# A change to a kernel

A Trainium2 kernel in raw Bass. Each change is traced through the code before it is run; then its result is given, and at the end why.

## The inputs

From the reference program:

~~~python
D_MODEL = 2048
BATCH = 1
SEQ = 256
DEPTH = 1
CONV_CH = 1024
CONV_K = 31
N_HEADS = 8
QK_NOPE = 128
QK_ROPE = 64
V_HEAD = 128
QK_HEAD = QK_NOPE + QK_ROPE
Q_LORA = 768
KV_LORA = 512
ATTN_CH = N_HEADS * V_HEAD
MIX_WIDTH = CONV_CH + ATTN_CH
IN_COLS = 2 * CONV_CH + Q_LORA + KV_LORA + QK_ROPE
ROPE_THETA = 10000.0
Q_BLOCK = 128
D_FF = ((8 * D_MODEL // 3 + 255) // 256) * 256
EPS = 1e-6
POOL_WIDTH = D_MODEL // 2
POOL_WINDOWS = (2, 4, 8, 16)
POOL_GROUP = POOL_WIDTH // len(POOL_WINDOWS)
LRU_WIDTH = D_MODEL // 2
LRU_HEADS = 8
LRU_HEAD_DIM = LRU_WIDTH // LRU_HEADS
CONV_WIDTH = 4
LRU_C = 8.0
MIX_WIDTH_2 = POOL_WIDTH + LRU_WIDTH
IN_PROJ_WIDTH = POOL_WIDTH + 2 * LRU_WIDTH
PEER_HEADS = 8
PEER_N_KEYS = 128
PEER_N_EXPERTS = PEER_N_KEYS * PEER_N_KEYS
PEER_D_KEY = 256
PEER_HALF = PEER_D_KEY // 2
PEER_TOPK = 16
PEER_CHUNK = 128
_drawn_inputs = setup_inputs
def setup_inputs(seed=0):
    out = dict(first_inputs(seed))
    for name, value in second_inputs(seed + 1).items():
        if name != "x":
            out[name + "_2"] = value
    return out
def setup_inputs(seed=0):
    import zlib
    import numpy as np
    out = dict(_drawn_inputs(seed))
    spreads = {}
    factors = {'conv_ln_b': 3.154,
     'norm1_g_2': 3.928,
     'pool_b_2': 7.617,
     'pool_scale_2': 18.987,
     'conv_b_2': 12.506,
     'gate_a_b_2': 64.0,
     'gate_x_b_2': 50.406,
     'norm2_g_2': 30.272,
     'norm_f_g_2': 7.851}
    for name, (base, spread) in spreads.items():
        noise = np.random.default_rng([zlib.crc32(name.encode()), seed]).standard_normal(out[name].shape)
        drawn = base * np.exp(spread * noise) if base else spread * noise
        out[name] = __import__('jax').numpy.asarray(drawn.astype(out[name].dtype))
    for name, factor in factors.items():
        out[name] = (out[name] * factor).astype(out[name].dtype)
    return out
~~~

## The kernel

This version passes the check below. Parts that the changes do not touch are left out, as marked.

~~~python
from contextlib import ExitStack
import numpy as np
import concourse.bass as bass
from concourse import mybir
ALU = mybir.AluOpType
ACT = mybir.ActivationFunctionType
AX = mybir.AxisListType
F32 = mybir.dt.float32
F32R = mybir.dt.float32r
I32 = mybir.dt.int32
U32 = mybir.dt.uint32
P = 128
S = 256
TT = S // P
D = 2048
DT = D // P
# ... lines 17 to 26 left out
EPS = 1e-6
# ... lines 28 to 34 left out
PH = 8
NKEY = 128
TOPK = 16
HSLOTS = TT * TOPK
SLOTS = PH * HSLOTS
# ... lines 40 to 65 stand in the diff
UNIT = 2048
KU = 8
CG = 256
HCH = 16
CHUNKS = [(c, min(HCH, FT - c)) for c in range(0, FT, HCH)]
def unit_plan():
    seq = [("in1", 26, True), ("kraw", 1, False), ("uq", HEADS, False), ("ukv", HEADS // 2, False), ("out1", 16, True)]
# ... lines 73 to 79 stand in the diff
        unit[name], piece[name], plain[name] = len(free), n_piece, n_plain
        for _ in range(n):
            loads.append({"kraw": 2, "uq": 4}.get(name, 1) + (loads[-RING] if len(loads) >= RING else 0))
# ... lines 83 to 89 left out
UNIT0, PIECE0, PLAIN0, FREE, LOADS = unit_plan()
# ... lines 91 to 105 left out
def param_columns():
    at, col = {}, 0
    for tile in PARAM_TILES:
        for name, rows in tile:
# ... lines 110 to 112 left out
def build(nc, A, out):
    PC, NPARAM = param_columns()
    n_param_dmas = sum(len(t) for t in PARAM_TILES)
    with ExitStack() as ctx:
        def sem(name):
            return ctx.enter_context(nc.semaphore(name))
        base = -(-nc.sbuf_base // 64) * 64
        place = {}
        at = base
# ... lines 122 to 125 left out
        def sb(name, region, start, shape, dt=F32):
            return nc.alloc_sbuf_tensor_at(name, shape, dt, offset=place[region] + 4 * start)
        raw = sb("raw", "raw", 0, [P, RING, UNIT])
        whi = sb("whi", "whi", 0, [P, 4, KU, P], F32R)
        wlo = sb("wlo", "wlo", 0, [P, 4, KU, P], F32R)
        xhi = sb("xhi", "xhi", 0, [P, DT, S], F32R)
        xlo = sb("xlo", "xlo", 0, [P, DT, S], F32R)
        res = sb("res", "res", 0, [P, DT, S])
        tmp = sb("tmp", "tmp", 0, [P, DT, S])
        mix = sb("mix", "mix", 0, [P, DT, S])
        r_at = [0]
        def keep(name, shape, dt=F32):
            n = int(np.prod(shape[1:]))
            t = sb(name, "rest", r_at[0], shape, dt)
# ... lines 140 to 143 left out
        ident = keep("ident", [P, P])
# ... lines 145 to 151 left out
        small = keep("small", [P, 64])
        x_stat = keep("x_stat", [P, 6])
        halfpi = keep("halfpi", [P, 1])
        iota16 = keep("iota16", [P, TOPK])
# ... lines 156 to 161 stand in the diff
        prow = sb("prow", "tmp", 0, [P, len(PARAM_TILES), P])
        xin = sb("xin", "mix", 0, [P, TT, D])
        xn = sb("xn", "arena", 0, [P, TT, D])
        xsq = sb("xsq", "xlo", 0, [P, TT, D])
# ... lines 166 to 190 left out
        win = sb("win", "arena", 8344, [P, WMAX + S])
        win2 = sb("win2", "arena", 8616, [P, WMAX + S])
        edge = sb("edge", "arena", 8888, [P, len(POOL_WINDOWS), WMAX])
        p_d = tmp[:, 0:8, :]
# ... lines 195 to 208 stand in the diff
        cand = sb("cand", "spare", 256, [P, TOPK * TOPK])
        cand2 = sb("cand2", "spare", 512, [P, TOPK * TOPK])
        top_v = sb("top_v", "spare", 768, [P, 2, TOPK])
# ... lines 212 to 215 left out
        cposi = sb("cposi", "spare", 896, [P, 2, TOPK], I32)
        cposf = sb("cposf", "spare", 928, [P, 2, TOPK])
        pl_all = ctx.enter_context(nc.psum_tensor("pl", [P, 2048], F32))
# ... lines 219 to 225 stand in the diff
        pos_in = sem("pos_in")
        slot_full = [sem(f"slot_full{n}") for n in range(RING)]
        w_hi = sem("w_hi")
        w_lo = sem("w_lo")
        piece_used = sem("piece_used")
        plain_used = sem("plain_used")
# ... lines 232 to 271 left out
        o_done = sem("o_done")
        o_ready = sem("o_ready")
        gate_scaled = sem("gate_scaled")
# ... lines 275 to 282 stand in the diff
        out1_ready = sem("out1_ready")
        res1_ready = sem("res1_ready")
        silu_ready = sem("silu_ready")
# ... lines 286 to 304 left out
        out2_ready = sem("out2_ready")
        tok_T = sem("tok_T")
        tok_r = sem("tok_r")
        key_T = sem("key_T")
        key_ready = sem("key_ready")
        wq_ready = sem("wq_ready")
        sc_done = sem("sc_done")
        sc_ready = sem("sc_ready")
        sel_max = sem("sel_max")
        sel_exp = sem("sel_exp")
        sel_ready = sem("sel_ready")
# ... lines 316 to 322 stand in the diff
        fin_sq = sem("fin_sq")
        fin_inv = sem("fin_inv")
        fin_rstd = sem("fin_rstd")
        fin_out = sem("fin_out")
        stored = sem("stored")
        dve_step = sem("dve_step")
        const_step = sem("const_step")
        def landed(unit):
            return 16 * LOADS[unit]
# ... lines 332 to 335 left out
        def two_tiles(a, g, i=None):
            return a[:, 2 * g:2 * g + 2, :] if i is None else a[:, bass.ds(i * 4 + 2 * g, 2), :]
# ... lines 338 to 341 left out
        def plain(unit, *shape):
            n = int(np.prod(shape))
            v = raw[:, unit % RING, 0:n]
            if len(shape) == 2:
                return v.rearrange("p (a b) -> p a b", a=shape[0])
            return v.rearrange("p (a b c) -> p a b c", a=shape[0], b=shape[1])
        IN1_COLS = [c for j in range(4) for c in (j * CG, CONV_CH + j * CG)] + [2 * CONV_CH + j * CG for j in range(5)]
        IN2_COLS = [CONV_CH + j * CG for j in range(4)] + [j * CG for j in range(4)] + [2 * CONV_CH + j * CG for j in range(4)]
        def in2_unit(g):
            name, first = ("in2a", 0) if g < 8 else ("in2b", 8) if g < 11 else ("in2c", 11)
# ... lines 352 to 354 left out
        def _(sp):
            for t in range(TT):
                sp.dma_start(xin[:, t, :], A["x"][0, t * P:(t + 1) * P, :]).then_inc(x_in[t], 16)
            def slot_free(unit, i=None, step=0):
                if unit < RING:
                    return
                split, count = FREE[unit - RING]
# ... lines 362 to 371 left out
            def group(unit, w, cols):
                for half in range(2):
                    slot_free(unit + half)
                    split_unit(unit + half, block_of(w, half * KU, KU, cols))
            def groups(unit, n, parts, halves_first=False):
                for m in range(4):
                    j, half = (m % 2, m // 2) if halves_first else (m // 2, m % 2)
                    w, cols, step, k0, k = parts[j]
                    slot_free(unit + m)
                    split_unit(unit + m, block_of(w, k0 + half * k, k, cols), k)
                with sp.Fori(1, n) as i:
                    for j, (w, cols, step, k0, k) in enumerate(parts):
                        for half in range(2):
                            u = unit + 2 * j + half
                            slot_free(u + RING, i, 8)
                            src = w[0, (k0 + half * k) * P:(k0 + (half + 1) * k) * P, bass.ds(i * step + cols, CG)]
                            split_unit(u, src.rearrange("(k p) c -> p k c", p=P), k)
# ... lines 389 to 413 left out
            for m in range(HEADS):
# ... lines 415 to 417 left out
                for a in range(2):
                    for at, c, m in ((a * NOPE, 0, NOPE), (2 * NOPE + a * ROPE, NOPE, ROPE)):
                        src = block_of(A["w_uq"], half * QLT // 2, QLT // 2, (2 * n + a) * QK + c, m)
                        sp.dma_start(w[:, :, at:at + m], src).then_inc(slot_full[u % RING], 16)
            for n in range(HEADS // 2):
# ... lines 423 to 425 left out
                sp.dma_start(plain(u, KVT, c), block_of(A["w_ukv"], 0, KVT, n * c, c)).then_inc(slot_full[u % RING], 16)
# ... lines 427 to 436 left out
            for n, w in enumerate(("gate_a_w_2", "gate_x_w_2")):
                u = UNIT0["gates"] + n
                slot_free(u)
                sp.dma_start(plain(u, 8, P), A[w][0].rearrange("h p c -> p h c")).then_inc(slot_full[u % RING], 16)
            for n in range(8, 12):
                if n == 11:
                    u = UNIT0["pool"]
                    slot_free(u)
# ... lines 445 to 466 stand in the diff
            def link(ins):
                steps[0] += 1
                ins.then_inc(const_step, 1)
                pool.wait_ge(const_step, steps[0])
# ... lines 471 to 495 left out
            for m, name in enumerate(WIDE):
# ... lines 497 to 502 left out
                nc.gpsimd.tensor_tensor(sq_sum[:], a, b, ALU.add).then_inc(sq_added, 1)
                pool.wait_ge(sq_added, 7 * m + 1)
                with pool.Fori(1, 4) as i:
                    for j in range(2):
                        pool.wait_ge(norm_sq, i * 2 + (n + j + 1))
                        pool.sem_inc(pool_step, 1)
                        a = sq_r[:, j] if sq is None else two_tiles(sq, j, i)
                        nc.gpsimd.tensor_tensor(sq_sum[:], sq_sum[:], a, ALU.add).then_inc(sq_added, 1)
                        pool.wait_ge(sq_added, i * 2 + (7 * m + j))
                        pool.sem_inc(pool_step, 1)
                if name in POOL_LO:
                    u, n = UNIT0[POOL_LO[name]], PIECE0[POOL_LO[name]]
                    for q in range(4):
                        w = raw[:, (u + q // 2) % RING, 0:KU * CG].rearrange("p (k f c) -> p k f c", k=KU, f=2)
                        pool.wait_ge(w_hi, n + q + 1)
# ... lines 518 to 532 stand in the diff
                    .then_inc(row_full[b], 16)
        @block.tensor
        def _(pe):
            mm = nc.tensor.matmul
# ... lines 537 to 542 left out
            for n in range(8):
# ... lines 544 to 547 left out
                x_tiles(xin, t, f4, pg[n % 3]).then_inc(x_T, 1)
            pe.wait_ge(par_in, 16 * n_param_dmas)
            for t, tile in enumerate(PARAM_TILES):
                rows = sum(r for _, r in tile)
# ... lines 552 to 569 left out
            def wide_total(name):
                n = NI[name]
                pe.wait_ge(norm_inv, n)
                pe.wait_ge(sq_added, 7 * (WIDE.index(name) + 1))
                mm(pnorm, ones[:], sq_sum[:, 0, :], start=True, stop=False)
                mm(pnorm, ones[:], sq_sum[:, 1, :], start=False, stop=True).then_inc(norm_sum, 1)
            def half_group(first, half, banks, xh=xhi, xl=xlo, k=KU, i=None, step=0, arriving=None):
# ... lines 577 to 590 left out
            def group(piece, banks, rest=None, **k):
                half_group(piece, 0, banks, **k)
                if rest:
                    pe.wait_ge(*rest)
                half_group(piece + 2, 1, banks, **k)
            PAIRS = (pl[0:2], pl[2:4])
# ... lines 597 to 602 left out
            def layer(piece, turns, ready, done=0, first=0, **k):
                with pe.Fori(first, turns) as i:
                    for j in range(2):
                        pe.wait_ge(ready, i * 2 + (done + j + 1))
                        group(piece + 4 * j, PAIRS[j], i=i, step=8, **k)
# ... lines 608 to 682 left out
            for hd in range(HEADS):
# ... lines 684 to 697 left out
                mm(pg[1 + hd % 2][:, P:S], v_tok[:, 1, v], probT[:, b + S:b + S + P], start=False, stop=True,
                   skip_group_check=True).then_inc(o_done, 1)
# ... lines 700 to 746 left out
            pe.sem_inc(plain_used, 2)
# ... lines 748 to 751 left out
            pe.wait_ge(slot_full[u % RING], landed(u))
# ... lines 753 to 762 left out
                last.then_inc(pool_done, 1)
            pe.wait_ge(pool_done, 4)
# ... lines 765 to 805 stand in the diff
                    pe.wait_ge(sc_ready, 2 * (n - 1))
                for m in range(4):
                    t, half = m // 2, m % 2
# ... lines 809 to 816 stand in the diff
            last.then_inc(rstd_T, 1)
            pe.wait_ge(norm_inv, NI["n2"] + 1)
            for m in range(8):
# ... lines 820 to 822 left out
                elif m == 5:
                    pe.wait_ge(sc_ready, 2)
                elif m >= 6:
                    pe.wait_ge(tok_r, m - 1)
                bank = pg[f4] if t == 0 else pl[3 - m % 2]
# ... lines 828 to 831 left out
            queries(1)
            pe.wait_ge(tok_r, 8)
            peer_scores(1)
# ... lines 835 to 840 stand in the diff
            def copy(o, i):
                return nc.scalar.activation(o, i, ACT.Copy)
            def four(bank):
                return bank[:].rearrange("p (a b) -> p a b", a=4)
            def two(bank):
                return bank[:].rearrange("p (a b) -> p a b", a=2)
            def norm_squares(n, src, sq):
                tiles = NORMS[n][1]
                for t in range(0, tiles, 4):
                    e = min(t + 4, tiles)
                    activation(sq[:, t:e, :], src[:, t:e, :], ACT.Square).then_inc(norm_sq, 1)
            def norm_root(n):
# ... lines 853 to 855 left out
                activation(rstd[:], invms[:], ACT.Sqrt).then_inc(norm_rstd, 1)
            def weights_hi(unit, piece, k=KU, i=None, step=0, halves=(0, 1)):
                for half in halves:
                    u = unit + half
                    act.wait_ge(slot_full[u % RING], landed(u) if i is None else i * (2 * step) + landed(u))
                    w = raw[:, u % RING, 0:k * CG].rearrange("p (k f c) -> p k f c", k=k, f=2)
                    for f in range(2):
                        n = piece + 2 * half + f
                        if n >= 4:
                            act.wait_ge(piece_used, n - 3 if i is None else i * step + (n - 3))
                        copy(whi[:, n % 4, 0:k, :], w[:, :, f, :]).then_inc(w_hi, 1)
# ... lines 867 to 907 left out
            PAIRS = (pl[0:2], pl[2:4])
# ... lines 909 to 952 left out
            def exponentials(hd):
# ... lines 954 to 958 left out
                activation(prob[:, b:b + P], score[:, b:b + P], ACT.Exp, bias=small[:, m:m + 1],
                           accum_out=small[:, m + 2:m + 3]).then_inc(exp_ready, 1)
                activation(prob[:, b + P:b + 3 * P], score[:, b + P:b + 3 * P], ACT.Exp, bias=small[:, m + 1:m + 2],
                           accum_out=small[:, m + 3:m + 4]).then_inc(exp_ready, 1)
# ... lines 963 to 991 left out
            def layer(name, turns, ready, dst, sq):
# ... lines 993 to 1067 left out
            for hd in range(8):
# ... lines 1069 to 1071 left out
                activation(l_r[:, hd, :], pg[hd % 3][:, 0:S], ACT.Sigmoid, bias=col("gate_a_b_2", hd)).then_inc(gates_ready, 1)
                activation(l_i[:, hd, :], pg[hd % 3][:, S:2 * S], ACT.Sigmoid, bias=col("gate_x_b_2", hd)).then_inc(gates_ready, 1)
# ... lines 1074 to 1077 left out
            for hd in range(8):
                activation(l_m[:, hd, :], l_r[:, hd, :], ACT.Tanh, scale=small[:, 16 + hd:17 + hd]).then_inc(decay, 1)
            act.wait_ge(decay, 8)
            for hd in range(8):
                activation(l_r[:, hd, :], l_r[:, hd, :], ACT.Exp, scale=small[:, 8 + hd:9 + hd]).then_inc(decay, 1)
            in2_hi(10)
            gelu(9)
            for hd in range(8):
                act.wait_ge(mult_arg, hd + 1)
                activation(l_m[:, hd, :], l_m[:, hd, :], ACT.Sqrt).then_inc(mult_ready, 1)
# ... lines 1088 to 1090 left out
            act.wait_ge(piece_used, PIECE0["out2"])
            for t in range(0, DT, 4):
                act.wait_ge(*((pool_y, t + 4) if t < 8 else (lru_y, t - 4)))
                copy(xhi[:, t:t + 4, :], mix[:, t:t + 4, :]).then_inc(x_hi, 1)
# ... lines 1095 to 1123 stand in the diff
                bank = four(pl[2 + n % 2])
                for t in range(TT):
                    copy(sc[t][:, n], bank[:, 2 * t:2 * t + 2]).then_inc(sc_ready, 1)
            def gate_exp(t, n):
                act.wait_ge(sel_max, t * PH + n + 1)
                at = t * HROWS + n * TOPK
# ... lines 1130 to 1140 stand in the diff
            for m in range(8):
                act.wait_ge(tok_T, m + 1)
# ... lines 1143 to 1167 stand in the diff
            steps = [0]
            def link(ins):
                steps[0] += 1
                ins.then_inc(dve_step, 1)
                dve.wait_ge(dve_step, steps[0])
            def norm_inverse(n, d):
# ... lines 1174 to 1177 left out
                V.reciprocal(invms[:], meansq[:]).then_inc(norm_inv, 1)
# ... lines 1179 to 1186 left out
            def weights_lo(unit, piece, k=KU, i=None, step=0, between=None, halves=(0, 1)):
                for half in halves:
                    u = unit + half
                    w = raw[:, u % RING, 0:k * CG].rearrange("p (k f c) -> p k f c", k=k, f=2)
                    for f in range(2):
                        n = piece + 2 * half + f
                        dve.wait_ge(w_hi, n + 1 if i is None else i * step + (n + 1))
                        V.tensor_tensor(wlo[:, n % 4, 0:k, :], w[:, :, f, :], whi[:, n % 4, 0:k, :].bitcast(F32), ALU.subtract)\
                            .then_inc(w_lo, 1)
                        if between:
                            between()
# ... lines 1198 to 1331 left out
            def layer(name, turns):
                u, n = UNIT0[name], PIECE0[name]
                weights_lo(u + 2, n + 4)
                with dve.Fori(1, turns) as i:
                    weights_lo(u, n, i=i, step=8)
                    weights_lo(u + 2, n + 4, i=i, step=8)
# ... lines 1338 to 1506 left out
            for g in range(4):
                dve.wait_ge(pool_done, g + 1)
                for f in range(2):
                    t = 2 * g + f
                    V.tensor_scalar(mix[:, t, :], pg[g % 3][:, f * S:(f + 1) * S], col("pool_b_2", t), col("pool_scale_2", t),
                                    ALU.add, ALU.mult).then_inc(pool_y, 1)
# ... lines 1513 to 1516 left out
            for q in range(2):
                input_lo("out2", mix, (4 * q,))
                for hd in range(4 * q, 4 * q + 4):
                    if hd % 2 == 0:
                        dve.wait_ge(gelu_ready, hd // 2 + 1)
                    V.tensor_tensor(mix[:, 8 + hd, :], l_xc[:, hd, :], l_gelu[:, hd, :], ALU.mult).then_inc(lru_y, 1)
# ... lines 1523 to 1525 left out
            dve.wait_ge(x_lo, 4 * (SPLITS["out2"] + 1))
            def out2_out(g, i=None):
                dve.wait_ge(piece_used, pc + 4 * (g + 1) if i is None else i * 8 + (pc + 4 * (g + 1)))
# ... lines 1529 to 1532 left out
                last.then_inc(out2_ready, 1)
                dve.wait_ge(out2_ready, 2 + g + 1 if i is None else i * 2 + (2 + g + 1))
                t = gain2 + 2 * g
# ... lines 1536 to 1558 stand in the diff
            def best(sets):
                for s, rest, v, ix in sets:
                    last = V.max(v[:, 0:8], s)
# ... lines 1562 to 1572 left out
            def best_keys(t, n):
                dve.wait_ge(sc_ready, 2 * n + t + 1)
                best([(sc[t][:, n, m, :], work[:, m, :], top_v[:, m, :], top_i[:, m, :]) for m in range(2)])
                V.tensor_copy(top_f[:], top_i[:])
                link(V.tensor_tensor(cand[:].rearrange("p (a b) -> p a b", a=TOPK),
                                     wide(top_v[:, 0, :], 2, [P, TOPK, TOPK]),
                                     wide(top_v[:, 1, :], 1, [P, TOPK, TOPK]), ALU.add))
            def choose(t, n):
# ... lines 1581 to 1584 left out
                at = t * HROWS + n * TOPK
# ... lines 1586 to 1597 left out
                for half in range(2):
                    last = V.tensor_reduce(cposf[:, half, :], picks[half], AX.X, ALU.add)
                link(last)
                V.scalar_tensor_tensor(expert[:, at:at + TOPK], cposf[:, 0, :], float(NKEY), cposf[:, 1, :],
# ... lines 1602 to 1624 stand in the diff
                    last = V.tensor_tensor(qh[:, n % 2, half, :], pl[n % 2][:, half * S:(half + 1) * S], rstd[:], ALU.mult)
                last.then_inc(wq_ready, 1)
            def row_weights(t, half):
                first = t * HROWS + half * 4 * TOPK
                s4 = small[:, 8 * half:8 * half + 4]
                g3 = gate[:, first:first + 4 * TOPK].rearrange("p (s k) -> p s k", k=TOPK)
                dve.wait_ge(sel_exp, t * PH + half * 4 + 4)
                link(V.tensor_reduce(s4, g3, AX.X, ALU.add))
                link(V.reciprocal(s4, s4))
# ... lines 1634 to 1701 stand in the diff
        'conv_b_2', 'gate_a_w_2', 'gate_a_b_2', 'gate_x_w_2', 'gate_x_b_2', 'lru_lambda_2', 'w_out_2', 'norm2_g_2',
        'peer_wq_2', 'peer_keys1_2', 'peer_keys2_2', 'peer_u_2', 'peer_v_2', 'norm_f_g_2']
def kernel(**inputs):
# ... lines 1705 to 1716 left out
~~~

## The check

Each version is built for the chip and then run in the instruction-level simulator with its race detector on. The run must end, and the outputs must be finite and agree with the reference within bounds. A version can fail by a data race, a semaphore race, a deadlock, NaN or inf, wrong values, a read of memory that it has not written, or a refusal by the build. The simulator fills memory that was never written with NaN and refuses most reads of bytes that still belong to an earlier tile.

## Change 1, to the kernel above

~~~diff
--- before.py
+++ after.py
@@ -40,26 +40,36 @@
 NEG = -3.0e38
 HROWS = PH * TOPK
 def row_order():
-    order = [("u", 0, n, k) for n in range(PH) for k in range(TOPK)]
-    for n in range(PH):
-        for k in range(TOPK):
-            order += [("u", 1, n, k), ("v", 0, n, k)]
-    return order + [("v", 1, n, k) for n in range(PH) for k in range(TOPK)]
+    def rows(table, t, heads):
+        return [(table, t, n, k) for n in heads for k in range(TOPK)]
+    low, high = range(PH // 2), range(PH // 2, PH)
+    order = rows("u", 0, low)
+    for u, v in ((rows("u", 0, high), rows("v", 0, low)), (rows("u", 1, low), rows("v", 0, high)),
+                 (rows("u", 1, high), rows("v", 1, low))):
+        for pair in zip(u, v):
+            order += pair
+    return order + rows("v", 1, high)
+def row_user(table, t, n, k):
+    if table == "u":
+        return "dot"
+    return "sum" if t == 1 and n >= PH // 2 and k % 2 == 0 else "add"
 ROW_ORDER = row_order()
 ROW_AT = {what: j for j, what in enumerate(ROW_ORDER)}
-ROWS_FIRST = 4
-ROWS_ALL = 15
+ROWS_FIRST = 11
+ROWS_ALL = 17
 ROWS_GROW = 64
 def row_buffers():
-    before, uses, plan = {}, {}, []
+    before, uses, count, plan = {}, {}, {}, []
     ring = list(range(ROWS_FIRST))
-    for j in range(len(ROW_ORDER)):
+    for j, what in enumerate(ROW_ORDER):
         if j == ROWS_GROW:
             ring = list(range(ROWS_FIRST, ROWS_ALL)) + ring[j % ROWS_FIRST:] + ring[:j % ROWS_FIRST]
         b = ring[j % ROWS_FIRST if j < ROWS_GROW else (j - ROWS_GROW) % ROWS_ALL]
         uses[b] = uses.get(b, 0) + 1
-        plan.append((b, uses[b], before.get(b, 0)))
-        before[b] = j + 1
+        user = row_user(*what)
+        count[user] = count.get(user, 0) + 1
+        plan.append((b, uses[b], count[user], before.get(b)))
+        before[b] = (user, count[user])
     return plan
 ROW_PLAN = row_buffers()
 RING = 4
@@ -73,7 +83,7 @@
     for j, (_, n) in enumerate(CHUNKS):
         seq += [(f"gu{j}", 2 * n, True), (f"down{j}", 16, True)]
     seq += [("in2a", 16, True), ("gates", 2, False), ("in2b", 6, True), ("pool", 1, False), ("in2c", 2, True),
-            ("out2", 16, True), ("keys", 2, False), ("wq", 16, True)]
+            ("keys", 2, False), ("out2", 16, True), ("wq", 16, False)]
     unit, piece, plain, free, loads = {}, {}, {}, [], []
     n_piece = n_plain = 0
     for name, n, split in seq:
@@ -156,6 +166,7 @@
         gate = keep("gate", [P, SLOTS])
         expert = keep("expert", [P, SLOTS], I32)
         dots = keep("dots", [P, SLOTS])
+        sq_sum_at = r_at[0]
         sq_sum = keep("sq_sum", [P, 2, S])
         sq_r = keep("sq_r", [P, 2, 2, S])
         CPAD = CONV_K - 1
@@ -195,14 +206,13 @@
         l_m = tmp[:, 8:16, :]
         l_r = mix[:, 8:16, :]
         acc = sb("acc", "arena", 0, [P, TT, D])
-        keysT = sb("keysT", "arena", TT * D, [P, 2 * PH, NKEY])
+        keysT = sb("keysT", "tmp", 0, [P, 2 * PH, NKEY])
         gain_d = sb("gain_d", "arena", TT * D + 2 * PH * NKEY, [P, D])
-        zhi = sb("zhi", "tmp", 0, [P, DT, S], F32R)
-        zlo = sb("zlo", "mix", 0, [P, DT, S], F32R)
-        homes = [("xlo", 0), ("xlo", D), ("res", 0), ("res", D)]
-        homes += [("raw", n * UNIT) for n in range(1, RING)]
-        homes += [(region, n * D) for region in ("whi", "wlo", "tmp", "mix") for n in range(2)]
+        homes = [("xlo", 0), ("xlo", D), ("whi", 0), ("whi", D), ("wlo", 0), ("wlo", D), ("tmp", D),
+                 ("arena", 2 * D), ("arena", 4 * D), ("res", 0), ("res", D)]
+        homes += [("raw", n * UNIT) for n in range(RING)] + [("mix", 0), ("mix", D)]
         row = [sb(f"row{n}", region, start, [P, D]) for n, (region, start) in enumerate(homes)]
+        diag = sb("diag", "rest", sq_sum_at, [P, 4, P])
         qh = sq_r
         sc = [sb(f"sc{t}", "xhi", t * 2 * PH * NKEY, [P, PH, 2, NKEY]) for t in range(TT)]
         work = sb("work", "spare", 0, [P, 2, NKEY])
@@ -219,7 +229,7 @@
         pg_all = ctx.enter_context(nc.psum_tensor("pg", [P, 2048], F32))
         pl = [pl_all[:, n * 512:(n + 1) * 512] for n in range(4)]
         pg = [pg_all[:, n * 512:(n + 1) * 512] for n in range(4)]
-        z_at = (sb("z0", "arena", 10240 - D, [P, D]), sb("z1", "raw", 0, [P, D]))
+        z_tok = pg_all
         pnorm = pg[3][:, 0:S]
         x_in = [sem(f"x_in{t}") for t in range(TT)]
         par_in = sem("par_in")
@@ -275,8 +285,6 @@
         silu_scaled = sem("silu_scaled")
         gelu_ready = sem("gelu_ready")
         z_scaled = sem("z_scaled")
-        z_hi = sem("z_hi")
-        z_lo = sem("z_lo")
         zgain_in = sem("zgain_in")
         rstd_T = sem("rstd_T")
         rstd_tok = sem("rstd_tok")
@@ -316,7 +324,13 @@
         gain_in = sem("gain_in")
         pool_step = sem("pool_step")
         row_full = [sem(f"row_full{n}") for n in range(ROWS_ALL)]
-        row_used = sem("row_used")
+        dot_done = sem("dot_done")
+        row_added = sem("row_added")
+        row_summed = sem("row_summed")
+        diag_ready = sem("diag_ready")
+        last_added = sem("last_added")
+        y_ready = sem("y_ready")
+        used_by = {"dot": dot_done, "add": row_added, "sum": row_summed}
         act_ready = sem("act_ready")
         weight_ready = sem("weight_ready")
         z_ready = sem("z_ready")
@@ -445,22 +459,23 @@
                     sp.dma_start(plain(u, 4, 2, 2 * P), A["pool_w_2"][0].rearrange("g (k p) c -> p g k c", p=P))\
                         .then_inc(slot_full[u % RING], 16)
                 group(in2_unit(n), A["w_in_2"], IN2_COLS[n])
-            groups(UNIT0["out2"], 4, [(A["w_out_2"], j * CG, 2 * CG, 0, KU) for j in range(2)])
             for n, w in enumerate(("peer_keys1_2", "peer_keys2_2")):
                 u = UNIT0["keys"] + n
                 slot_free(u)
                 sp.dma_start(plain(u, PH, P), A[w][0].rearrange("h p c -> p h c")).then_inc(slot_full[u % RING], 16)
+            groups(UNIT0["out2"], 4, [(A["w_out_2"], j * CG, 2 * CG, 0, KU) for j in range(2)])
             sp.wait_ge(lru_y, 8)
             sp.dma_start(gain_d[:], A["norm2_g_2"].broadcast_to([P, D])).then_inc(zgain_in, 16)
-            groups(UNIT0["wq"], 4, [(A["peer_wq_2"], j * CG, 2 * CG, 0, KU) for j in range(2)])
+            for n in range(PH):
+                group(UNIT0["wq"] + 2 * n, A["peer_wq_2"], n * CG)
             sp.wait_ge(z_ready, TT)
             sp.dma_start(gain_d[:], A["norm_f_g_2"].rearrange("(a n) -> a n", a=1).broadcast_to([P, D])).then_inc(gain_in, 16)
             for t in range(TT):
-                for half in range(2):
-                    c = slice(half * D // 2, (half + 1) * D // 2)
-                    sp.wait_ge(fin_out, 2 * t + half + 1)
-                    sp.dma_start(out[0, t * P:(t + 1) * P, c], acc[:, t, c]).then_inc(stored, 16)
-            sp.wait_ge(stored, 2 * 16 * TT)
+                for q in range(4):
+                    sp.wait_ge(fin_out, 4 * t + q + 1)
+                    sp.dma_start(out[0, t * P:(t + 1) * P, q * 512:(q + 1) * 512], acc[:, t, q * 512:(q + 1) * 512])\
+                        .then_inc(stored, 16)
+            sp.wait_ge(stored, 4 * 16 * TT)
         @block.gpsimd
         def _(pool):
             steps = [0]
@@ -518,15 +533,16 @@
                         nc.gpsimd.tensor_tensor(wlo[:, (n + q) % 4], w[:, :, q % 2, :], whi[:, (n + q) % 4].bitcast(F32),
                                                 ALU.subtract).then_inc(w_lo, 1)
             for j, (table, t, n, k) in enumerate(ROW_ORDER):
-                b, _, used = ROW_PLAN[j]
+                b, _, _, before = ROW_PLAN[j]
                 if table == "u" and k == 0:
                     pool.wait_ge(sel_ready, t * PH + n + 1)
-                if j == 2:
+                if j == ROWS_FIRST - 2:
                     pool.wait_ge(tok_r, 8)
                 if j == ROWS_GROW:
                     pool.wait_ge(sc_ready, 2 * PH)
-                if used:
-                    pool.wait_ge(row_used, used)
+                if before:
+                    user, count = before
+                    pool.wait_ge(used_by[user], count)
                 at = t * HROWS + n * TOPK + k
                 nc.gpsimd.indirect_dma_start(row[b][:], None, A["peer_u_2" if table == "u" else "peer_v_2"][0],
                                              bass.IndirectOffsetOnAxis(ap=expert[:, at:at + 1], axis=0))\
@@ -765,41 +781,37 @@
             pe.sem_inc(plain_used, 1)
             pe.wait_ge(in2_ready, 12)
             group(PIECE0["in2b"] + 12, PAIRS[1])
-            for j in range(2):
-                pe.wait_ge(out2_ready, j + 1)
-                group(PIECE0["out2"] + 4 * j, PAIRS[j], arriving="out2")
-            layer(PIECE0["out2"], 4, out2_ready, first=1)
+            pe.wait_ge(out2_ready, 1)
+            half_group(PIECE0["out2"], 0, PAIRS[0], arriving="out2")
             pe.wait_ge(pool_y, 8)
             for n in range(4):
                 u = UNIT0["keys"] + n // 2
                 pe.wait_ge(slot_full[u % RING], landed(u))
-                if n == 3:
-                    pe.wait_ge(key_ready, 1)
                 for f in range(4):
-                    last = nc.tensor.transpose(pg[n % 3][:, f * P:(f + 1) * P], plain(u, PH, P)[:, n % 2 * 4 + f, :], ident[:])
+                    last = nc.tensor.transpose(pg[n][:, f * P:(f + 1) * P], plain(u, PH, P)[:, n % 2 * 4 + f, :], ident[:])
                 last.then_inc(key_T, 1)
             pe.wait_ge(key_T, 4)
             pe.sem_inc(plain_used, 2)
-            wide_total("n2")
-            pe.wait_ge(z_lo, 8)
-            def queries(n):
-                bank, first = pl[n % 2], PIECE0["wq"] + 4 * n
-                pe.wait_ge(wq_ready, n + 1)
-                for half in range(2):
-                    for f in range(2):
-                        m = first + 2 * half + f
-                        q = bank[:, f * S:(f + 1) * S]
-                        pe.wait_ge(w_hi, m + 1)
-                        for t in range(KU):
-                            x = half * KU + t
-                            mm(q, whi[:, m % 4, t, :], zhi[:, x, :], start=(half == 0 and f == 0 and t == 0), stop=False,
-                               skip_group_check=True)
-                            mm(q, whi[:, m % 4, t, :], zlo[:, x, :], start=False, stop=False, skip_group_check=True)
-                        pe.wait_ge(w_lo, m + 1)
-                        for t in range(KU):
-                            last = mm(q, wlo[:, m % 4, t, :], zhi[:, half * KU + t, :], start=False,
+            half_group(PIECE0["out2"] + 2, 1, PAIRS[0], arriving="out2")
+            pe.wait_ge(out2_ready, 2)
+            group(PIECE0["out2"] + 4, PAIRS[1])
+            layer(PIECE0["out2"], 4, out2_ready, first=1)
+            pe.wait_ge(key_ready, 4)
+            pe.wait_ge(z_scaled, 8)
+            def queries(n, halves=(0, 1)):
+                bank = pl[n % 2]
+                for half in halves:
+                    if half == 0:
+                        pe.wait_ge(wq_ready, n + 1)
+                    u = UNIT0["wq"] + 2 * n + half
+                    pe.wait_ge(slot_full[u % RING], landed(u))
+                    w = plain(u, KU, 2, P)
+                    for t in range(KU):
+                        for f in range(2):
+                            first = half == 0 and t == 0 and f == 0
+                            last = mm(bank[:, f * S:(f + 1) * S], w[:, t, f, :], mix[:, half * KU + t, :], start=first,
                                       stop=(half == 1 and t == KU - 1), skip_group_check=True)
-                        last.then_inc(piece_used, 1)
+                    last.then_inc(plain_used, 1)
             def peer_scores(n):
                 pe.wait_ge(wq_ready, n + 3)
                 if n >= 2:
@@ -809,8 +821,9 @@
                     last = mm(pl[2 + n % 2][:, m * P:(m + 1) * P], qh[:, n % 2, half, t * P:(t + 1) * P], keysT[:, half * PH + n, :],
                               start=True, stop=True)
                 last.then_inc(sc_done, 1)
-            queries(0)
-            pe.wait_ge(key_ready, 4)
+            queries(0, (0,))
+            wide_total("n2")
+            queries(0, (1,))
             peer_scores(0)
             for t in range(TT):
                 last = nc.tensor.transpose(pl[3][:, t * P:(t + 1) * P], rstd[:, t * P:(t + 1) * P], ident[:])
@@ -835,6 +848,29 @@
             for n in range(2, PH):
                 queries(n)
                 peer_scores(n)
+            def add_row(t, n, k):
+                b, use, at, _ = ROW_PLAN[ROW_AT["v", t, n, k]]
+                pe.wait_ge(diag_ready, at)
+                pe.wait_ge(row_full[b], 16 * use)
+                last_row = (n, k) == (PH - 1, TOPK - 1)
+                for q in range(4):
+                    last = mm(pl[q], diag[:, (at - 1) % 4, :], row[b][:, q * 512:(q + 1) * 512],
+                              start=(t == 1 and n == 0 and k == 0), stop=last_row, skip_group_check=True)
+                    if t == 1 and last_row:
+                        last.then_inc(last_added, 1)
+                if not (t == 1 and last_row):
+                    last.then_inc(row_added, 1)
+            pe.wait_ge(sc_ready, 2 * PH)
+            for q in range(4):
+                mm(pl[q], ident[:], acc[:, 0, q * 512:(q + 1) * 512], start=True, stop=False, skip_group_check=True)
+            for n in range(PH):
+                for k in range(TOPK):
+                    add_row(0, n, k)
+            pe.wait_ge(fin_sq, 1)
+            for n in range(PH):
+                for k in range(TOPK):
+                    if row_user("v", 1, n, k) == "add":
+                        add_row(1, n, k)
         @block.scalar
         def _(act):
             activation = nc.scalar.activation
@@ -1095,29 +1131,27 @@
                 if t == 0:
                     gelu(11)
             u, pc = UNIT0["out2"], PIECE0["out2"]
-            def query_input(g, i=None):
+            def query_squares(g, i=None):
                 act.wait_ge(z_scaled, g + 1 if i is None else i * 2 + (g + 1))
-                copy(two_tiles(zhi, g, i), two_tiles(mix, g, i)).then_inc(z_hi, 1)
                 if g >= 2 or i is not None:
                     k = 7 * WIDE.index("n2") + g - 2
                     act.wait_ge(sq_added, max(k, 7 * WIDE.index("n2") + 1) if i is None else i * 2 + k)
                 activation(sq_r[:, g % 2], two_tiles(res, g, i), ACT.Square).then_inc(norm_sq, 1)
+            for n in range(4):
+                act.wait_ge(key_T, n + 1)
+                copy(keysT[:, 4 * n:4 * n + 4, :], four(pg[n])).then_inc(key_ready, 1)
             weights_hi(u + 2, pc + 4)
-            query_input(0)
+            query_squares(0)
             weights_hi(u + 4, pc + 8)
-            query_input(1)
+            query_squares(1)
             weights_hi(u + 6, pc + 12)
-            query_input(2)
+            query_squares(2)
             with act.Fori(2, 4) as i:
                 weights_hi(u, pc, i=i, step=8)
-                query_input(-1, i)
+                query_squares(-1, i)
                 weights_hi(u + 2, pc + 4, i=i, step=8)
-                query_input(0, i)
-            weights_hi(UNIT0["wq"], PIECE0["wq"])
-            query_input(7)
-            for n in range(4):
-                act.wait_ge(key_T, n + 1)
-                copy(keysT[:, 4 * n:4 * n + 4, :], four(pg[n % 3])).then_inc(key_ready, 1)
+                query_squares(0, i)
+            query_squares(7)
             norm_root(NI["n2"])
             def score_copy(n):
                 act.wait_ge(sc_done, n + 1)
@@ -1130,11 +1164,21 @@
                 g = gate[:, at:at + TOPK]
                 activation(g, g, ACT.Exp).then_inc(sel_exp, 1)
             def gelu_dots(t, half):
-                act.wait_ge(row_used, ROW_AT["u", t, half * 4 + 3, TOPK - 1] + 1)
+                act.wait_ge(dot_done, t * HROWS + (half + 1) * 4 * TOPK)
                 at = t * HROWS + half * 4 * TOPK
                 d = dots[:, at:at + 4 * TOPK]
                 activation(d, d, ACT.Gelu_apprx_tanh).then_inc(act_ready, 1)
-            weights_hi(UNIT0["wq"] + 2, PIECE0["wq"] + 4)
+            def weight_matrix(t, n, k):
+                at = ROW_PLAN[ROW_AT["v", t, n, k]][2]
+                if n % 4 == 0 and k == 0:
+                    act.wait_ge(weight_ready, 2 * t + n // 4 + 1)
+                if at > 4:
+                    act.wait_ge(row_added, at - 4)
+                c = t * HROWS + n * TOPK + k
+                activation(diag[:, (at - 1) % 4, :], ident[:], ACT.Copy, scale=dots[:, c:c + 1]).then_inc(diag_ready, 1)
+            def final_root(t):
+                act.wait_ge(fin_inv, t + 1)
+                activation(small[:, 36 + t:37 + t], small[:, 34 + t:35 + t], ACT.Sqrt).then_inc(fin_rstd, 1)
             score_copy(0)
             act.wait_ge(rstd_T, 1)
             copy(small[:, 56:56 + TT], pl[3][:, 0:TT * P].rearrange("p (t c) -> p t c", t=TT)[:, :, 0]).then_inc(rstd_tok, 1)
@@ -1143,25 +1187,44 @@
                 t, f4 = m // 4, m % 4
                 copy(acc[:, t, f4 * 512:(f4 + 1) * 512], pg[f4] if t == 0 else pl[3 - m % 2]).then_inc(tok_r, 1)
             for n in range(1, PH):
-                if n + 1 < PH:
-                    weights_hi(UNIT0["wq"] + 2 * (n + 1), PIECE0["wq"] + 4 * (n + 1))
                 score_copy(n)
-            for n in range(PH):
+            for n in range(PH // 2 + 1):
                 gate_exp(0, n)
-                if n == 5:
-                    gelu_dots(0, 0)
-            gate_exp(1, 0)
+            gelu_dots(0, 0)
+            for n in range(PH // 2):
+                for k in range(TOPK):
+                    weight_matrix(0, n, k)
+                    if k == 9:
+                        gate_exp(*((0, n + 5) if n < 3 else (1, 0)))
             gelu_dots(0, 1)
-            for n in range(1, PH):
-                gate_exp(1, n)
-                if n == 5:
-                    gelu_dots(1, 0)
+            for n in range(PH // 2, PH):
+                for k in range(TOPK):
+                    weight_matrix(0, n, k)
+                    if k == 9:
+                        gate_exp(1, n - 3)
+            act.wait_ge(row_added, HROWS)
+            copy(acc[:, 0, :], pl_all[:]).then_inc(y_ready, 1)
+            act.wait_ge(y_ready, 1)
+            activation(pl_all[:], acc[:, 0, :], ACT.Square, accum_out=small[:, 32:33]).then_inc(fin_sq, 1)
+            gelu_dots(1, 0)
+            for n in range(PH // 2):
+                for k in range(TOPK):
+                    weight_matrix(1, n, k)
+                    if k == 9 and n < 3:
+                        gate_exp(1, n + 5)
+                    if n == 1 and k == 0:
+                        final_root(0)
             gelu_dots(1, 1)
-            for t in range(TT):
-                act.wait_ge(row_used, ROW_AT["v", t, PH - 1, TOPK - 1] + 1)
-                activation(z_at[t][:], acc[:, t, :], ACT.Square, accum_out=small[:, 32 + t:33 + t]).then_inc(fin_sq, 1)
-                act.wait_ge(fin_inv, t + 1)
-                activation(small[:, 36 + t:37 + t], small[:, 34 + t:35 + t], ACT.Sqrt).then_inc(fin_rstd, 1)
+            activation(small[:, 60:61], halfpi[:], ACT.Sqrt)
+            for n in range(PH // 2, PH):
+                for k in range(TOPK):
+                    if row_user("v", 1, n, k) == "add":
+                        weight_matrix(1, n, k)
+            for q in range(4):
+                act.wait_ge(y_ready, q + 2)
+                activation(pl[q], acc[:, 1, q * 512:(q + 1) * 512], ACT.Square, accum_out=small[:, 40 + q:41 + q])\
+                    .then_inc(fin_sq, 1)
+            final_root(1)
         @block.vector
         def _(dve):
             V = nc.vector
@@ -1536,23 +1599,14 @@
                 gains = par[:, t:t + 2] if i is None else par[:, bass.ds(i * 4 + t, 2)]
                 V.tensor_tensor(two_tiles(mix, g, i), two_tiles(res, g, i), gains.unsqueeze(2).broadcast_to([P, 2, S]), ALU.mult)\
                     .then_inc(z_scaled, 1)
-            def query_input(g, i=None):
-                dve.wait_ge(z_hi, g + 1 if i is None else i * 2 + (g + 1))
-                V.tensor_tensor(two_tiles(zlo, g, i), two_tiles(mix, g, i), two_tiles(zhi, g, i).bitcast(F32), ALU.subtract)\
-                    .then_inc(z_lo, 1)
             weights_lo(u + 2, pc + 4)
             out2_out(0)
             with dve.Fori(1, 4) as i:
                 weights_lo(u, pc, i=i, step=8)
                 out2_out(-1, i)
-                query_input(-2, i)
                 weights_lo(u + 2, pc + 4, i=i, step=8)
                 out2_out(0, i)
-                query_input(-1, i)
-            weights_lo(UNIT0["wq"], PIECE0["wq"])
             out2_out(7)
-            query_input(6)
-            query_input(7)
             norm_scale(NI["n2"], D)
             def wide(ap, axis, shape):
                 return ap.unsqueeze(axis).broadcast_to(shape)
@@ -1602,23 +1656,21 @@
                                        ALU.mult, ALU.add).then_inc(sel_ready, 1)
                 dve.wait_ge(sel_ready, t * PH + n + 1)
             def product(t, n, k):
-                j = ROW_AT["u", t, n, k]
-                b, use, _ = ROW_PLAN[j]
+                b, use, _, _ = ROW_PLAN[ROW_AT["u", t, n, k]]
                 at = t * HROWS + n * TOPK + k
                 dve.wait_ge(row_full[b], 16 * use)
-                V.tensor_tensor_reduce(row[b][:], row[b][:], z_at[t][:], 1.0, 0.0, ALU.mult, ALU.add, dots[:, at:at + 1])\
-                    .then_inc(row_used, 1)
-            def accumulate(t, n, k):
-                j = ROW_AT["v", t, n, k]
-                b, use, _ = ROW_PLAN[j]
-                at = t * HROWS + n * TOPK + k
+                V.tensor_tensor_reduce(row[b][:], row[b][:], z_tok[:], 1.0, 0.0, ALU.mult, ALU.add, dots[:, at:at + 1])\
+                    .then_inc(dot_done, 1)
+            def sum_row(n, k):
+                b, use, count, _ = ROW_PLAN[ROW_AT["v", 1, n, k]]
+                at = HROWS + n * TOPK + k
                 dve.wait_ge(row_full[b], 16 * use)
-                if n or k:
-                    dve.wait_ge(row_used, j if t else j - 1)
-                V.scalar_tensor_tensor(acc[:, t, :], row[b][:], dots[:, at:at + 1], acc[:, t, :], ALU.mult, ALU.add)\
-                    .then_inc(row_used, 1)
+                if count > 1:
+                    dve.wait_ge(row_summed, count - 1)
+                V.scalar_tensor_tensor(acc[:, 1, :], row[b][:], dots[:, at:at + 1], acc[:, 1, :], ALU.mult, ALU.add)\
+                    .then_inc(row_summed, 1)
             def queries(n):
-                dve.wait_ge(piece_used, PIECE0["wq"] + 4 * (n + 1))
+                dve.wait_ge(plain_used, PLAIN0["wq"] + 2 * (n + 1))
                 if n >= 2:
                     dve.wait_ge(sc_done, n - 1)
                 for half in range(2):
@@ -1634,68 +1686,77 @@
                 link(V.tensor_tensor(g3, g3, wide(s4, 2, [P, 4, TOPK]), ALU.mult))
                 dve.wait_ge(act_ready, 2 * t + half + 1)
                 w = slice(first, first + 4 * TOPK)
-                link(V.tensor_tensor(dots[:, w], gate[:, w], dots[:, w], ALU.mult))
-            def final(t):
+                V.tensor_tensor(dots[:, w], gate[:, w], dots[:, w], ALU.mult).then_inc(weight_ready, 1)
+            def final_scale(t):
+                link(V.tensor_scalar(small[:, 34 + t:35 + t], small[:, 32 + t:33 + t], 1.0 / D, EPS, ALU.mult, ALU.add))
+                V.reciprocal(small[:, 34 + t:35 + t], small[:, 34 + t:35 + t]).then_inc(fin_inv, 1)
+            def final_rows(t):
                 dve.wait_ge(gain_in, 16)
-                dve.wait_ge(fin_sq, t + 1)
-                link(V.tensor_scalar(small[:, 34 + t:35 + t], small[:, 32 + t:33 + t], 1.0 / D, EPS, ALU.mult, ALU.add))
-                link(V.reciprocal(small[:, 34 + t:35 + t], small[:, 34 + t:35 + t]))
-                dve.sem_inc(fin_inv, 1)
                 dve.wait_ge(fin_rstd, t + 1)
-                for half in range(2):
-                    c = slice(half * D // 2, (half + 1) * D // 2)
+                for q in range(4):
+                    c = slice(q * 512, (q + 1) * 512)
                     V.scalar_tensor_tensor(acc[:, t, c], acc[:, t, c], small[:, 36 + t:37 + t], gain_d[:, c], ALU.mult, ALU.mult)\
                         .then_inc(fin_out, 1)
-            weights_lo(UNIT0["wq"] + 2, PIECE0["wq"] + 4)
             queries(0)
             best_keys(0, 0)
             choose(0, 0)
             dve.wait_ge(rstd_tok, 1)
             dve.wait_ge(zgain_in, 16)
             dve.wait_ge(tok_r, 4)
-            V.scalar_tensor_tensor(z_at[0][:], acc[:, 0, :], small[:, 56:57], gain_d[:], ALU.mult, ALU.mult).then_inc(z_ready, 1)
+            V.scalar_tensor_tensor(z_tok[:], z_tok[:], small[:, 56:57], gain_d[:], ALU.mult, ALU.mult).then_inc(z_ready, 1)
             dve.wait_ge(z_ready, 1)
-            queries(1)
-            for n in range(PH):
-                t1, n1 = (0, n + 1) if n + 1 < PH else (1, 0)
-                for q in range(4):
-                    for k in range(4 * q, 4 * q + 4):
-                        product(0, n, k)
-                    if q == 0:
-                        best_keys(t1, n1)
-                    elif q == 1:
-                        choose(t1, n1)
-                    m = 2 * n + q // 2 + 1
-                    if q % 2:
-                        if 2 <= m < PH:
-                            queries(m)
-                        if m + 1 < PH:
-                            weights_lo(UNIT0["wq"] + 2 * (m + 1), PIECE0["wq"] + 4 * (m + 1))
-                if n == 5:
-                    row_weights(0, 0)
-            dve.wait_ge(sc_ready, 2 * PH)
+            EVICT = {(0, 1): 1, (0, 8): 2, (0, 13): 3, (1, 1): 4, (1, 8): 5, (1, 13): 6, (2, 1): 7}
+            for n in range(PH // 2):
+                for k in range(TOPK):
+                    product(0, n, k)
+                    if (n, k) in EVICT:
+                        queries(EVICT[n, k])
+                    if k == 5:
+                        best_keys(0, n + 1)
+                    if k == 9:
+                        choose(0, n + 1)
+            for n in range(PH // 2, PH):
+                for k in range(TOPK):
+                    product(0, n, k)
+                    if n == 4 and k == 1:
+                        row_weights(0, 0)
+                    if k == 3:
+                        best_keys(*((0, n + 1) if n + 1 < PH else (1, 0)))
+                    if k == 7:
+                        choose(*((0, n + 1) if n + 1 < PH else (1, 0)))
             dve.wait_ge(tok_r, 8)
-            V.scalar_tensor_tensor(z_at[1][:], acc[:, 1, :], small[:, 57:58], gain_d[:], ALU.mult, ALU.mult).then_inc(z_ready, 1)
+            dve.wait_ge(dot_done, HROWS)
+            V.scalar_tensor_tensor(z_tok[:], acc[:, 1, :], small[:, 57:58], gain_d[:], ALU.mult, ALU.mult).then_inc(z_ready, 1)
             dve.wait_ge(z_ready, 2)
             for n in range(PH):
                 for k in range(TOPK):
                     product(1, n, k)
-                    accumulate(0, n, k)
+                    if k == 1 and n % 4 == 0:
+                        row_weights(n // 4, 1 - n // 4)
                     if n + 1 < PH and k == 3:
                         best_keys(1, n + 1)
                     if n + 1 < PH and k == 7:
                         choose(1, n + 1)
-                    if n == 0 and k == 7:
-                        row_weights(0, 1)
-                    if n == 5 and k == 15:
-                        row_weights(1, 0)
+                    if n == 4 and k == 15:
+                        dve.wait_ge(fin_sq, 1)
+                        final_scale(0)
+                    if n == 5 and k == 5:
+                        final_rows(0)
             row_weights(1, 1)
-            for n in range(PH):
+            dve.wait_ge(weight_ready, 4)
+            for n in range(PH // 2, PH):
                 for k in range(TOPK):
-                    accumulate(1, n, k)
-                    if n == 0 and k == 7:
-                        final(0)
-            final(1)
+                    if row_user("v", 1, n, k) == "sum":
+                        sum_row(n, k)
+            dve.wait_ge(row_summed, PH // 2 * TOPK // 2)
+            for q in range(4):
+                c = slice(q * 512, (q + 1) * 512)
+                dve.wait_ge(last_added, q + 1)
+                V.tensor_tensor(acc[:, 1, c], acc[:, 1, c], pl[q], ALU.add).then_inc(y_ready, 1)
+            dve.wait_ge(fin_sq, 5)
+            link(V.tensor_reduce(small[:, 33:34], small[:, 40:44], AX.X, ALU.add))
+            final_scale(1)
+            final_rows(1)
 _INS = ['x', 'positions', 'pre_mix_norm', 'w_in', 'q_norm', 'w_uq', 'kv_norm', 'w_ukv', 'conv_w', 'conv_b', 'conv_ln_g',
         'conv_ln_b', 'conv_out_norm', 'attn_out_norm', 'w_out', 'post_mix_norm', 'pre_ffn_norm', 'w_gate', 'w_up',
         'w_down', 'post_ffn_norm', 'norm1_g_2', 'w_in_2', 'pool_w_2', 'pool_b_2', 'pool_scale_2', 'conv_w_2',
~~~

### Trace

1. The hunks, in order.
- Row order and buffers: `ROW_ORDER` in half-head groups, users "dot", "add" and "sum", 11 then 17 buffers, `ROW_PLAN` as 4-tuples.
- `unit_plan`: "keys" ahead of "out2", and "wq" unsplit.
- Buffers: `keysT` into `tmp`, new `homes`, `diag` over `sq_sum`, `z_tok = pg_all`, and `zhi`/`zlo` gone.
- Semaphores: `dot_done`, `row_added`, `row_summed`, `diag_ready`, `last_added`, `y_ready`; `row_used`, `z_hi`, `z_lo` removed.
- SP: keys before out2, eight `group` calls for wq, four stores a token tile.
- Pool: per-user waits.
- PE: key transposes inside out2, fp32 queries, `add_row` into `pl`.
- ACT: `query_squares`, `weight_matrix`, the final squares.
- DVE: no weight or input splits for wq, products from PSUM, `sum_row`, a quartered finish.

2. Do the counts agree with the consumers? "dot" is numbered in the order u0 low, u0 high, u1 low, u1 high, and DVE calls `product` in that order. "add" runs 64, 128, 192, then 32 odd k of t=1 high, 224 in all. PE's `add_row` and ACT's `weight_matrix` follow the same order. "sum" has 4 heads × 8 = 32, matching `PH // 2 * TOPK // 2`. The last row (7, 15) is odd, hence "add"; it alone skips `row_added`, and no later row waits for it.

3. Buffer reuse. At j=64 the ring is 11..16, then positions 9, 10, 0..8. Row 64 waits `sc_ready` 16, so all wq reads of `raw` and `mix` are over before homes 11..16 are loaded. For j<64: xlo, whi and wlo end with out2, long before `sel_ready` 1. Rows 9 and 10 are `res`, and `if j == ROWS_FIRST - 2: pool.wait_ge(tok_r, 8)` is exactly j=9. Arena: `acc` 0..4096, row 7 4096..6144, `gain_d` 6144..8192, row 8 8192..10240, ending where old `z0` ended. Disjoint.

4. Weight ring. The slots in front of out2 are in2c0, in2c1, keys0, keys1. out2+2 needs the keys freed. PE does `half_group(PIECE0["out2"], 0, ...)`, whose own weight pieces come from out2+0, then the transposes and `pe.sem_inc(plain_used, 2)`. ACT's key copies precede `weights_hi(u + 2, ...)`, and PE needs those pieces only after `key_T` 4. No cycle.

5. `keysT` in `tmp` 0..2048 overlays `p_d`. PE waited `pool_done` 4 and `pool_y` 8 before the transposes, so ACT's copy behind `key_T` follows the pool matmuls. `pg[3]` receives the fourth transpose; `pnorm` shares it, but `pe.wait_ge(key_ready, 4)` precedes `wide_total("n2")`. Closed.

6. Queries. wq unit bytes are [P, 8, 256]; `plain(u, KU, 2, P)` views 2048 floats. The stationary and moving operands are both F32, and `mix` is complete by `z_scaled` 8. `first` starts the bank once; f=1 finds cleared bits and overwrites, as the Trainium skill's page on PSUM states for `first_mm`. Each half increments `plain_used`, and DVE waits `PLAIN0["wq"] + 2 * (n + 1)`. Counts agree.

7. Does `queries(0, (0,))` ahead of `wide_total("n2")` hang? It waits `wq_ready` 1, and `peer_scores(n)` waits n+3, so two increments come before DVE's `queries`. Their origin is left out. If `norm_scale` gave them there would be a cycle; no printed line shows that. This stays open as a risk. The squares do not block: `query_squares(7)` needs only `z_scaled` 8 and the Pool sums.

8. `qh = sq_r` is written by DVE after `plain_used`, which PE raises after `wide_total` waited all `sq_added`. `diag` is 512 floats, as is `sq_sum`; ACT writes it long after that sum. `sq_sum_at` is taken directly before the `keep`.

9. PSUM sharing. t=0 token tiles stay in `pg`; `dve.wait_ge(tok_r, 4)` means ACT has read all four banks before DVE scales in place. `tensor_tensor_reduce` has one PSUM input. The t=1 rewrite waits `dot_done` 128. PE then works in `pl` only. The identity matmul of `acc[:, 0]` follows `sc_ready` 16, and `peer_scores(7)` already waited for the last query eviction, so all `pl` banks are read.

10. Middle trips for deadlock. First phase: `EVICT` runs queries(1) at (0,1), and best_keys(0,1) at k=5 needs it. queries(7) comes at (2,1), before row 64 is needed. Row u(0,4,9) is j=82 and reuses j=65, v(0,0,0), which needs its add. Its weight comes from `row_weights(0, 0)` after product (4,1), whose rows are j=64 and 66. `gelu_dots(0, 0)` follows gate_exp(0,4), whose choose ran at n=3, k=9.

11. ACT at n=0, k=9 waits gate_exp(0,5), from DVE's choose at (4,7): j=78, inside the first 17, free. At n=1, k=9 it waits for choose at (5,7), j=110, reusing 93 = low v index 14; ACT has issued up to index 25. The offset repeats each head. gate_exp(1,0) needs choose at (7,7); u(0,7,15), j=190, needs low v index 54, already issued.

12. t=1: `row_weights(0, 1)` at (0,1) needs u j=194, reusing 177 = index 56, present. It needs sel_exp 8 and act_ready 2, both earlier on ACT. gate_exp(1,4) at n=7, k=9 needs choose at (3,7), j=302, reusing 285 = high index 46, while ACT is at 57. `row_weights(1, 0)` at (4,1) needs j=322, reusing 305 = index 56, and act_ready 3, after the t=0 finish. That finish needs row_added 128, v j=319, reusing 302, already dotted.

13. Final parts. `final_scale(0)` at (4,15): j=350 reuses 333 = v1 index 6. ACT reaches n=1, k=0 before waiting `fin_inv` 1, so index 6 is issued. `final_rows(0)` at (5,5) needs `fin_rstd` 1 from there. `row_weights(1, 1)` needs dot_done 256 and sel_exp 16, from gate_exp(1,7) at ACT n=2, k=9, whose choose is at (6,7). Closed.

14. `diag` slots: `act.wait_ge(row_added, at - 4)` guards the fourth-back matmul, PE finishing matmuls in program order by the Trainium skill's TensorE page. DVE's `dots` product precedes by `weight_ready` 2t + n//4 + 1.

15. The `pl` handover: ACT copies after row_added 128 and squares into `pl_all` after `y_ready` 1. PE restarts each bank after `fin_sq` 1. At the end DVE reads bank q after `last_added` q+1, and ACT writes it after `y_ready` q+2. No two engines meet in one bank. `y_ready` has two incrementers, but DVE's first comes behind PE's second pass, itself behind ACT's.

16. Arithmetic: diag times row sums weight × row in fp32; t=1 keeps the residual in `acc[:, 1]` and adds `pl`. Squares in small 40..43 are summed into 33. `ACT.Copy` takes a [P, 1] scale; the ScalarE page allows pointer scales.

17. Weighing: every traced ring, bank and count closes. The riskiest new access is the reuse of v-row buffers, closed by `pool.wait_ge(used_by[user], count)`. The residual doubt is the unseen `wq_ready` start, which would hang. The forecast is a pass.

Verdict before the run: it passes the check (chance of passing: 75 in 100).

### Result

The version failed with a data race.

~~~text
RaceCondition: Single-core race (core 0)
READ(dots_72) without proper synchronization with prior op WRITE(dots_72) which is Activation instruction #999, but this READ is only synchronized with Activation instructions through #995.
Prior Instruction I-11248 : ACT Activation wait:S[dot_done]>=256 out=[dt.float32@dots_72_set+192:[[256, 128], [1, 64]]] in=[dt.float32@dots_72_set+192:[[256, 128], [1, 64]], 0, 1, 0] func=ActivationFunctionType.Gelu_apprx_tanh  update:S[act_ready]++1
Current Instruction I-11251 : ACT Activation wait:S[row_added]>=189 out=[dt.float32@diag_126_set:[[512, 128], [1, 128]]] in=[dt.float32@ident_58_set:[[128, 128], [1, 128]], 0, dt.float32@dots_72_set+193:[[256, 128], [1, 1]], 0] func=ActivationFunctionType.Copy  update:S[diag_ready]++1
~~~

## Trying a fix

The current instruction is ACT's `weight_matrix(1, 4, 1)`: it scales `ident` by `dots` column 193 = 128 + 4 * 16 + 1, and its wait `row_added` >= 189 is `at - 4` for `at` = 193. The prior instruction is the Gelu of `gelu_dots(1, 1)`, which writes columns 192 to 255. `weight_matrix` waits for `weight_ready` only where `n % 4 == 0 and k == 0`, but in the last head group `row_user` gives every even k to "sum", so ACT's loop starts at k = 1 and no wait for 4 is issued. The read is ordered neither after the Gelu nor after DVE's `row_weights(1, 1)` product into the same columns. The repair can supply `weight_ready` 4 ahead of that loop; that wait covers both writes, because the product follows `act_ready` 4. The other three groups include k = 0, and DVE's `sum_row` loop has its own wait.

~~~diff
--- before.py
+++ after.py
@@ -1217,4 +1217,5 @@
             gelu_dots(1, 1)
             activation(small[:, 60:61], halfpi[:], ACT.Sqrt)
+            act.wait_ge(weight_ready, 4)
             for n in range(PH // 2, PH):
                 for k in range(TOPK):
~~~

The fourth `weight_ready` increment follows the product, which follows the Gelu, so every odd-k read finds finished weights. It needs `act_ready` 4, posted by ACT before the new wait, and products whose buffers depend only on low-group rows already issued, so no cycle appears. The tail behind it is newly exposed: `last_added` reaches 4, `y_ready` 5, `fin_sq` 5 and `fin_out` 8, all matching their waits. The remaining risk is a fault in that tail or in the values. Chance of passing: 88 in 100.

The patched version passed the check.

The run confirms that the one added wait for `weight_ready` 4 is enough under the check, with the whole tail behind it; the patched version was not run on a chip. The patch cures the fault and keeps all of the change. One phrase is wrong: the buffers do not "depend only on low-group rows": u(1, 4, 0), j=320, reuses j=303, v(0, 7, 7). ACT issued that row earlier too, so no cycle follows.

## Why change 1 failed

The deciding rule is that a read on ACT must be ordered after each write that it uses: by a wait where the writer is another engine, as with DVE's product, and by a wait or an explicit drain where it is the reader's own, as with the Gelu on ACT. It comes from the code and the message; the Trainium skill's architecture page calls unsynced concurrent access a real hazard. Before the change DVE alone read the weights, in `accumulate`, behind its own `link`. The message names only the ACT pair, but a chip could also build `diag` from the Gelu value without its gate.

The trace in hindsight. Step 14 went wrong: "DVE's `dots` product precedes by `weight_ready` 2t + n//4 + 1". It took the formula as waited for in every half, without checking that the guarding call takes place. Step 2 had already recorded that t = 1 high keeps only odd k. Putting the two together gives 4 as a value ACT never waits for, before any run. Step 13 followed `row_weights(1, 1)` for deadlock only, not for who waits on its result.

Step 17's claim that every traced count closes falls with step 14. Step 7's open doubt about `wq_ready` is no fault under this check, since the patched version keeps those lines. The recounted row numbers in steps 10 to 13 hold.

To carry over. When a wait is issued only at a group's first index and a change makes one caller skip some indices, list which calls that caller really makes and confirm that one of them meets the wait's condition.
